# A change to a kernel

A Trainium2 kernel in raw Bass. Each change is traced through the code before it is run; then its result is given, and at the end why.

## The inputs

From the reference program:

~~~python
D_MODEL = 1024
BATCH = 1
SEQ = 512
DEPTH = 2
N_MIXERS = 2
NORM_EPS = 1e-6
MLA_HEADS = 8
MLA_Q_LORA = 384
MLA_KV_LORA = 256
MLA_NOPE = 128
MLA_ROPE = 64
MLA_V = 128
ROPE_THETA = 10000.0
ATTN_QBLOCK = 128
HG_HEADS = 8
HG_DK = D_MODEL // HG_HEADS
HG_DV = D_MODEL // HG_HEADS
HG_CHUNK = 64
PEER_HEADS = 8
PEER_NKEYS = 128
PEER_EXPERTS = PEER_NKEYS * PEER_NKEYS
PEER_QDIM = 256
PEER_HALF = PEER_QDIM // 2
PEER_TOPK = 16
PEER_TBLOCK = 128
kernel_name = 'hybrid_mla_hgrn2_peer'
_drawn_inputs = setup_inputs
def setup_inputs(seed: int = 0) -> dict:
    key = jax.random.key(seed)
    ks = jax.random.split(key, 20)
    n_a = (DEPTH + N_MIXERS - 1) // N_MIXERS
    n_b = DEPTH // N_MIXERS
    F = HG_HEADS * HG_DK
    E = HG_HEADS * HG_DV
    def nrm(k, shape, scale):
        return jax.random.normal(k, shape, jnp.float32) * scale
    def gain(k, shape):
        return 1.0 + 0.02 * jax.random.normal(k, shape, jnp.float32)
    return {
        'x': nrm(ks[0], (BATCH, SEQ, D_MODEL), 1.0),
        'positions': jnp.broadcast_to(jnp.arange(SEQ, dtype=jnp.int32), (BATCH, SEQ)),
        'ln_mix': gain(ks[1], (DEPTH, D_MODEL)),
        'ln_ffn': gain(ks[2], (DEPTH, D_MODEL)),
        'ln_final': gain(ks[3], (D_MODEL,)),
        'mla_w_in': nrm(ks[4], (n_a, D_MODEL, MLA_Q_LORA + MLA_KV_LORA + MLA_ROPE), D_MODEL ** -0.5),
        'mla_q_norm': gain(ks[5], (n_a, MLA_Q_LORA)),
        'mla_w_q_up': nrm(ks[6], (n_a, MLA_Q_LORA, MLA_HEADS * (MLA_NOPE + MLA_ROPE)), MLA_Q_LORA ** -0.5),
        'mla_kv_norm': gain(ks[7], (n_a, MLA_KV_LORA)),
        'mla_w_kv_up': nrm(ks[8], (n_a, MLA_KV_LORA, MLA_HEADS * (MLA_NOPE + MLA_V)), MLA_KV_LORA ** -0.5),
        'mla_w_out': nrm(ks[9], (n_a, MLA_HEADS * MLA_V, D_MODEL), (MLA_HEADS * MLA_V) ** -0.5),
        'hg_w_in': nrm(ks[10], (n_b, D_MODEL, 2 * F + 2 * E), D_MODEL ** -0.5),
        'hg_lb': nrm(ks[11], (DEPTH, F), 0.5),
        'hg_out_norm': gain(ks[12], (n_b, E)),
        'hg_w_out': nrm(ks[13], (n_b, E, D_MODEL), E ** -0.5),
        'peer_w_q': nrm(ks[14], (DEPTH, D_MODEL, PEER_HEADS * PEER_QDIM), D_MODEL ** -0.5),
        'peer_sub_keys': nrm(ks[15], (DEPTH, PEER_HEADS, 2, PEER_NKEYS, PEER_HALF), PEER_HALF ** -0.5),
        'peer_u': nrm(ks[16], (DEPTH, PEER_EXPERTS, D_MODEL), D_MODEL ** -0.5),
        'peer_v': nrm(ks[17], (DEPTH, PEER_EXPERTS, D_MODEL), (PEER_HEADS * PEER_TOPK) ** -0.5),
    }
def setup_inputs(seed=0):
    import zlib
    import numpy as np
    out = dict(_drawn_inputs(seed))
    spreads = {}
    factors = {'ln_mix': 3.158,
     'ln_ffn': 41.147,
     'ln_final': 9.027,
     'mla_q_norm': 8.0,
     'mla_kv_norm': 8.0,
     'hg_out_norm': 18.052}
    for name, (base, spread) in spreads.items():
        noise = np.random.default_rng([zlib.crc32(name.encode()), seed]).standard_normal(out[name].shape)
        drawn = base * np.exp(spread * noise) if base else spread * noise
        out[name] = __import__('jax').numpy.asarray(drawn.astype(out[name].dtype))
    for name, factor in factors.items():
        out[name] = (out[name] * factor).astype(out[name].dtype)
    return out
~~~

## The kernel

This version passes the check below. Parts that the changes do not touch are left out, as marked.

~~~python
from contextlib import ExitStack
import numpy as np
import concourse.bass as bass
from concourse import mybir
ALU = mybir.AluOpType
ACT = mybir.ActivationFunctionType
AX = mybir.AxisListType
F32 = mybir.dt.float32
F32R = mybir.dt.float32r
BF16 = mybir.dt.bfloat16
F16 = mybir.dt.float16
I32 = mybir.dt.int32
U32 = mybir.dt.uint32
P = 128
SEQ, DM = 512, 1024
TT = SEQ // P
KC = DM // P
HEADS = 8
EPS = 1e-6
Q_LORA, KV_LORA, NOPE, ROPE = 384, 256, 128, 64
QC, VC = Q_LORA // P, KV_LORA // P
Q_TILES = HEADS + HEADS * ROPE // P
PARTNER = [lane ^ 16 for lane in range(32)]
ATT_SCALE = float(NOPE + ROPE) ** -0.5
THETA = 10000.0
NKEYS, TOPK = 128, 16
HK = HEADS * TOPK
# ... lines 28 to 46 left out
QUADS = D // 4
# ... lines 48 to 54 left out
FIRST_DVE_LOW = 36
ROUTES_AT = 38
FIRST_QUAD, END_QUAD = 41, 118
# ... lines 58 to 62 left out
BASE, N_TILES = {}, 0
for _name, _n in STREAM:
    BASE[_name] = N_TILES
    N_TILES += _n
C_ID, C_ONE, C_IOTA, C_CAUSAL, C_INV, C_SGN, C_COLS = 0, 128, 256, 384, 512, 513, 514
G_NAMES = [("mix0", KC), ("ffn0", KC), ("mix1", KC), ("ffn1", KC), ("q", QC), ("kv", VC), ("out", KC),
           ("lb0", KC), ("lb1", KC)]
G_AT, G_COLS = {}, 0
for _name, _n in G_NAMES:
    G_AT[_name] = G_COLS
# ... lines 73 to 82 left out
def octets_at(step):
    first = [FIRST_QUAD] + [group_at(g) + 1 for g in range(QUADS // 4 - 1)]
    return [2 * g + b for g, at in enumerate(first) for b in range(2) if step == at + b]
def dots_before(tile):
    first = FIRST_DVE_LOW - RING + 1
# ... lines 88 to 98 left out
class Banks:
    def __init__(self):
        self.bank, self.before, self.ready, self.frees = {}, {}, {}, {}
        self.signals = 0
        self.count = {"act": 0, "dve": 0, "exp": 0, "state": 0, "kd": 0, "sum": 0, "spread": 0, "gate": 0}
        self.turn, self.last, self.under = {}, {}, {}
    def add(self, key, frees, tile=None, banks=tuple(range(8))):
        n = self.turn.get(banks, 0)
        self.turn[banks] = n + 1
        bank = self.bank[key] = banks[n % len(banks)]
        self.before[key] = self.last.get(bank)
        self.last[bank] = key
        if tile is None:
            self.signals += 1
            self.ready[key] = ("ps_ready", self.signals)
        else:
            self.ready[key] = ("tile_used", tile + 1)
        self.count[frees] += 1
        self.frees[key] = (frees, self.count[frees])
SPREAD_AT = {(5, 7): 0, (6, 3): 1, (6, 6): 2, (7, 3): 3}
LAST_GATE = [8 * HEADS - k for k in (12, 11, 10, 8, 6, 4, 3, 2)]
ROOTS = [(0, 4), (4, 7), (7, 8)]
# ... lines 121 to 127 left out
def recurrence():
    part = 0
    while part < KC:
        yield "gate", 0, part
        part += 1
    for n in range(8 * HEADS + 2):
        h, p = divmod(n, 8)
        if n < 8 * HEADS:
# ... lines 136 to 142 left out
            for k in range(gate_parts(h, p)):
                yield "gate", part // KC, part % KC
                part += 1
# ... lines 146 to 153 left out
    yield "spread", 4, 0
    yield "hss", HEADS - 1, 0
    yield "spread", 5, 0
    yield "spread", 6, 0
    yield "project", 2, (0, 1, 2, 3)
    yield "spread", 7, 0
def plan():
    b = Banks()
    def norm(k, banks=tuple(range(8))):
        for c in range(KC):
            b.add(("xT", k, c), "dve", None, banks)
    def eight(name, last_tile, frees, banks=tuple(range(8))):
        for n in range(8):
            b.add((name, n), frees, last_tile if n == 7 else None, banks)
    norm(0)
    for m in range(6):
        b.add(("z", m), "dve" if m == 5 else "act", BASE["z"] + m)
        if m in (3, 5):
            b.add(("zss", m // 5), "sum")
    for m in range(Q_TILES):
        end = 3 * m + 2
        last = end % 8 == 7 or m == Q_TILES - 1
        b.add(("q_up", m), "act" if m < HEADS else "dve", BASE["q_up"] + end // 8 if last else None)
    for m in range(8):
# ... lines 178 to 184 stand in the diff
    for n in range(AHEAD, 4 * HEADS + AHEAD + 1):
        if n < 4 * HEADS:
            b.add(("s", n), "exp", None, (0, 1, 2, 3))
        if AHEAD <= n < 4 * HEADS + AHEAD:
            b.add(("pT", n - AHEAD), "act", None, (4, 5))
        if n > AHEAD and (n - AHEAD) % 4 == 0:
            b.add(("o", (n - AHEAD) // 4 - 1), "dve", None, (6, 7))
    after_heads = (0, 1, 2, 3, 4, 6, 5, 7)
    eight("mla_out", BASE["mla_out"] + 7, "dve", after_heads)
    def peer(layer):
        banks = tuple(range(8)) if layer else after_heads
        norm(2 * layer + 1, banks)
        for n in range(17):
            if n < 16:
                b.add((f"pq{layer}", n), "act", BASE[f"pq{layer}"] + n, banks)
            if n >= 1:
                b.add((f"sc{layer}", n - 1), "act", None, banks)
        for n in range(2 * DENSE_T):
            if n == 0:
                b.under[layer] = [b.last[bank] for bank in range(4)]
            b.add((f"v{layer}", n), "dve", BASE[f"v{layer}"] + NKEYS - 1 if n == 2 * DENSE_T - 1 else None,
                  (4, 5, 6, 7, 0, 1))
    peer(0)
    norm(2)
    for n in range(8):
        b.add(("hg_q", n), "act", BASE["hg_q"] + n)
    for n in range(8):
        b.add(("hg_f", n), "act", BASE["hg_f"] + n)
    eight("hg_i", BASE["hg_i"] + 7, "act", (2, 3, 6, 0, 1, 4, 5, 7))
    for what, h, p in recurrence():
        if what == "a":
            b.add(("a", h, p), "dve", None, (0, 1))
        elif what == "gate":
# ... lines 218 to 225 left out
def model(nc, x, pos, consts, masks, gains, fgain, frows, mla_t, hg_t, pq_t, keys_t, u_t, u_rows, v_t, out):
    jobs = plan()
    ctx = ExitStack()
    with ctx:
# ... lines 230 to 232 left out
        def sem(name):
            if name not in sems:
                sems[name] = ctx.enter_context(nc.semaphore(name))
            return sems[name]
        acts_dram = nc.dram_tensor("acts_dram", [NKEYS, P, D], F32, kind="Internal").ap()
        gates_dram = nc.dram_tensor("gates_dram", [GG, P, HALVES, GF, HALF_TOK], F32, kind="Internal").ap()
        PS = ctx.enter_context(nc.psum_tensor("PS", [P, 8, 512], F32))
# ... lines 240 to 242 left out
        x_hi = sb("x_hi", [P, KC, SEQ], F32R)
        x_lo = sb("x_lo", [P, KC, SEQ], F32R)
# ... lines 245 to 248 left out
        gain = sb("gain", [P, G_COLS])
# ... lines 250 to 253 left out
        ident = const[:, C_ID:C_ID + P]
# ... lines 255 to 257 left out
        keep = mask[:, 0:SEQ]
        iota_pairs = mask[:, M_IOTA:M_PAIR].rearrange("p (e w) -> p e w", w=2)
        pair16 = mask[:, M_PAIR:M_COLS].rearrange("p (a w) -> p a w", w=2)
        level_mask = [mask[:, SEQ + P * n:SEQ + P * (n + 1)] for n in range(8)]
        def f32(ap):
            return ap.bitcast(F32)
# ... lines 264 to 268 left out
            names = "abcd"[:len(shape)]
            return ap.rearrange(f"p ({' '.join(names)}) -> p {' '.join(names)}", **dict(zip(names, shape)))
        zT = cut(0, 5, SEQ)
        cosT, sinT = cut(3584, SEQ), cut(4096, SEQ)
# ... lines 273 to 278 stand in the diff
        posi = tmp[:, 1, :].bitcast(I32)
        scaled = cut(22176, TT, DM)
        act_st = cut(0, RING, D)
        act_ld = cut(RING * D, RING, D)
# ... lines 283 to 290 left out
        qT = cut(9216, 2, SEQ)
# ... lines 292 to 311 left out
        gk, gq, gb, gg_, gv = (cut(4096 * n, HEADS, SEQ) for n in range(5))
        def keys_and_queries(h, m):
            both = arena[:, h * SEQ:h * SEQ + SEQ]
            return bass.AP(both.tensor, both.offset,
                           [list(both.ap[0]), [2 * m, SEQ // (2 * m)], [HEADS * SEQ + m, 2], [1, m]])
        vrec = gv.rearrange("p a b -> p (a b)").rearrange("p (t d) -> p t d", t=TT)
        R0 = 20480
        e_all, diff, xx = cut(R0, 2, SEQ), cut(R0 + 1024, 2, SEQ), cut(R0 + 2048, 2, SEQ)
        kdec, kdT = cut(R0 + 3072, SEQ), cut(R0 + 3584, TT, P)
        a_sb = cut(R0 + 4096, 2, SEQ)
        state = cut(R0 + 5120, 3, P)
        lbt = cut(26272, 4, KC)
# ... lines 324 to 326 left out
        ps_ready, tile_used = sem("ps_ready"), sem("tile_used")
# ... lines 328 to 335 left out
        row_in = [sem(f"row_in{n}") for n in range(ROWS)]
        gelu_done = sem("gelu_done")
        gate_moved = sem("gate_moved")
        gates_made = sem("gates_made")
# ... lines 340 to 345 stand in the diff
            return PS[:, jobs.bank[key], :]
        def ready(eng, key):
            name, count = jobs.ready[key]
            eng.wait_ge(sem(name), count)
        def free(ins, key):
            return ins.then_inc(freed[jobs.frees[key][0]], 1)
        def was_freed(eng, key):
            frees, count = jobs.frees[key]
            eng.wait_ge(freed[frees], count)
# ... lines 355 to 379 left out
        blocks = {
            "z": mla_t, "pq0": pq_t[0], "u0": u_t[0], "v0": v_t[0], "hg_q": hg_t, "pq1": pq_t[1],
# ... lines 382 to 385 left out
        def _(sp):
# ... lines 387 to 396 left out
            sp.dma_start(gain[:, :], gains).then_inc(sem("gain_in"), 16)
# ... lines 398 to 456 left out
        def _(pool):
            def lows(first, end):
                for n in range(first, end):
                    pool.wait_ge(hi_ready, n + 1)
                    pool.tensor_tensor(w_lo[:, n % RING, :], w_raw[:, n % RING, :], f32(w_hi[:, n % RING, :]),
                                       ALU.subtract).then_inc(pool_low, 1)
            def gather(layer, first, end):
                for k in range(first, end):
# ... lines 465 to 468 left out
                    at = row_at[:, k % HK:k % HK + 1]
# ... lines 470 to 480 left out
            def take_diff(n):
# ... lines 482 to 485 left out
                if k == 0:
                    b4 = chunked(gb[:, h, :])
                    ins = pool.tensor_tensor(chunked(d), b4[:, :, P - 1:P].broadcast_to([P, TT, P]), b4,
                                             ALU.subtract)
                else:
                    m = P >> k
                    bb = gb[:, h, :].rearrange("p (b m) -> p b m", m=2 * m)
                    ins = pool.tensor_tensor(d.rearrange("p (b m) -> p b m", m=2 * m), bb,
# ... lines 494 to 509 left out
        def _(act):
# ... lines 511 to 515 left out
            def high(n, slot, lap):
                act.wait_ge(landed[slot], lap * 16 + 16)
                if n >= RING:
                    act.wait_ge(tile_used, n - (RING - 1))
                act.activation(w_hi[:, slot, :], w_raw[:, slot, :], ACT.Copy).then_inc(hi_ready, 1)
            def next_high(n):
                if n + RING < N_TILES:
                    high(n + RING, n % RING, (n + RING) // RING)
            def square_of_resid(k, i):
# ... lines 525 to 529 left out
                act.activation(scaled[:, t, :], resid[:, t, :], ACT.Square, accum_out=stat[:, t:t + 1])\
# ... lines 531 to 538 left out
                        square_of_resid(k, i)
                    if k == 0 and i >= 1:
                        root_of_mean(k, i - 1)
                    if k >= 1:
                        root_of_mean(k, i)
# ... lines 544 to 557 stand in the diff
            act.dma_start(ident, consts[:, 0:P]).then_inc(sem("ident_in"), 16)
            act.wait_ge(sem("one_made"), 1)
            act.activation(stat[:, 12:13], stat[:, 12:13], ACT.Sqrt)
            norm(0)
            for n in range(2, RING):
                high(n, n, 0)
# ... lines 564 to 569 left out
            def latent_high(m):
                act.wait_ge(sem("latent_room"), m + 1)
                act.wait_ge(sem("latent"), m + 1)
                act.activation(x_hi[:, m, :], zT[:, m, :], ACT.Copy).then_inc(sem("latent_high"), 1)
            for m in range(5):
                if m == 3:
                    latent_root(0)
                ready(act, ("z", m))
                act.activation(qn[:, m, :], PSb(("z", m)), ACT.Square).then_inc(sem("latent_sq"), 1)
                free(act.activation(zT[:, m, :], PSb(("z", m)), ACT.Copy), ("z", m))
                if m == 2:
                    sine(0)
                next_high(BASE["z"] + m)
            for m in range(QC):
                latent_high(m)
# ... lines 585 to 590 stand in the diff
                        latent_high(k)
# ... lines 592 to 597 stand in the diff
            next_high(BASE["q_up"] + (3 * Q_TILES - 1) // 8)
# ... lines 599 to 604 stand in the diff
                ready(act, ("v_up", n))
                free(act.activation(vtok[:, n // 2, (n % 2) * 512:(n % 2) * 512 + 512],
                                    PSb(("v_up", n)), ACT.Copy), ("v_up", n))
            def exponent(n):
                w = (n % 4 + 1) * P
                act.wait_ge(sem("bias"), n + 1)
                if n >= AHEAD:
                    ready(act, ("pT", n - AHEAD))
                k = n % AHEAD
                free(act.activation(prob[:, k, 0:w], PSb(("s", n))[:, 0:w], ACT.Exp, bias=row_bias[k],
                                    scale=ATT_SCALE, accum_out=row_sum[k]), ("s", n))
            def head_high(h):
                ready(act, ("o", h))
                act.activation(x_hi[:, h, :], PSb(("o", h)), ACT.Copy).then_inc(sem("o_high"), 1)
# ... lines 619 to 628 left out
            for n in range(4 * HEADS):
                h, qt = n // 4, n % 4
                ready(act, ("pT", n))
                if qt == 0 and h >= 2:
                    ready(act, ("o", h - 2))
                free(act.activation(pT[:, h % 2, 0:qt + 1, qt * P:(qt + 1) * P],
                                    PSb(("pT", n))[:, 0:(qt + 1) * P].rearrange("p (j q) -> p j q", q=P),
                                    ACT.Copy), ("pT", n))
# ... lines 637 to 640 left out
            next_high(BASE["v_up"])
            next_high(BASE["v_up"] + 1)
# ... lines 643 to 645 left out
            def experts(layer):
                bu, bv, bq = BASE[f"u{layer}"], BASE[f"v{layer}"], BASE[f"pq{layer}"]
                if layer == 0:
                    act.sem_inc(gelu_done, 4)
                    act.sem_inc(gate_moved, 4)
# ... lines 651 to 675 left out
                def move_gates(q):
# ... lines 677 to 680 left out
                    act.activation(
                        gate_st[:, h % 2].rearrange("p g f t -> p (g f) t")[:, :, 4 * k:4 * k + 4],
                        PS[:, 4 + q % 4, :].rearrange("p (t e) -> p e t", t=4),
                        ACT.Copy, scale=1.0 / GATE_UNIT).then_inc(gate_moved, 1)
                def far_gelu_of(b):
                    part = slice(b * HK // 4, (b + 1) * HK // 4)
                    act.wait_ge(sem("dotted"), HK * layer + (b + 1) * HK // 4)
                    act.activation(far_gelu[:, part], far_act[:, part], ACT.Gelu).then_inc(sem("far_gelu"), 1)
                def product_high(c):
# ... lines 690 to 694 left out
                    act.activation(product_at(x_hi, c),
                                   product[:, c % RING, :].rearrange("p (t n) -> p t n", n=P),
                                   ACT.Copy).then_inc(sem("product_high"), 1)
# ... lines 698 to 737 left out
            def gate_tanh(h):
                ready(act, ("hg_g", h))
                act.activation(gg_[:, h, :], PSb(("hg_g", h)), ACT.Tanh, scale=0.5).then_inc(sem("gate_tanh"), 1)
# ... lines 741 to 767 left out
            def roots(b):
                first, last = ROOTS[b]
# ... lines 770 to 772 left out
            def gated_high(h):
# ... lines 774 to 776 left out
                act.activation(x_hi[:, h, :], gq[:, h, :], ACT.Copy).then_inc(sem("gated_high"), 1)
# ... lines 778 to 824 left out
            for half in range(2):
                w = slice(half * 512, half * 512 + 512)
                act.wait_ge(sem("half_done"), half + 1)
                act.activation(scaled[:, t, w], resid[:, t, w], ACT.Square, accum_out=stat[:, 13 + half:14 + half])\
# ... lines 829 to 831 left out
        def _(dve):
# ... lines 833 to 837 left out
            def wide(ap, shape, at):
                return ap.unsqueeze(at).broadcast_to(shape)
# ... lines 840 to 848 left out
            def scale_rows(k, i):
                t = tile_order(k)[i]
                reciprocal_root(k, i)
                dve.tensor_scalar(scaled[:, t, :], resid[:, t, :], stat[:, t:t + 1], None, ALU.mult)\
                   .then_inc(sem("scaled"), 1)
            def norm(k, name=None, scale=scale_rows):
                for i in range(TT + 1):
                    if i == 1 and k in (2, 4):
                        scale(k, 0)
                    if i < TT and (i or k not in (2, 4)):
                        if name is not None:
                            add_to_resid(name, tile_order(k)[i])
                        if i >= 2 or i == 1 and k not in (2, 4):
                            scale(k, i - 1)
                        mean_square(k, i)
                    if i == TT:
# ... lines 865 to 875 stand in the diff
                    part = resid[:, t, (n % 2) * 512:(n % 2) * 512 + 512]
                    ready(dve, (name, n))
                    free(dve.tensor_tensor(part, part, PSb((name, n)), ALU.add), (name, n))
                was_freed(dve, (name, 2 * t + 1))
                dve.sem_inc(sem("resid_done"), 1)
            dve.memset(stat[:, 12:13], 1.0).then_inc(sem("one_made"), 1)
            norm(0)
# ... lines 883 to 888 left out
            def whole_turns(n):
                chain(dve.tensor_scalar(turns, angle, INV_2PI, 0.25 * n, ALU.mult, ALU.add))
                chain(dve.tensor_scalar(turns, turns, ROUNDER, None, ALU.add))
                chain(dve.tensor_scalar(turns, turns, ROUNDER, None, ALU.subtract))
# ... lines 893 to 900 left out
            def rotate(dst, key):
                turned, ps = tmp[:, 2, :], PSb(key)
                ready(dve, key)
                chain(dve.tensor_tensor(turned, ps, sinT, ALU.mult))
                chain(dve.tensor_tensor(dst, ps, cosT, ALU.mult))
                chain(dve.stream_shuffle(ps, turned, PARTNER))
                free(dve.tensor_tensor(dst, dst, ps, ALU.add), key)
            def sum_of_squares(ms):
                total = qn[:, ms[0], :]
                for m in ms[1:]:
                    dve.wait_ge(sem("latent_sq"), m + 1)
                    ins = dve.tensor_tensor(total, total, qn[:, m, :], ALU.add)
# ... lines 913 to 915 left out
            def latent_mean(n):
                ready(dve, ("zss", n))
                if n == 0:
                    dve.wait_ge(sem("sines"), 1)
                free(dve.tensor_scalar(tmp[:, 0, :], PSb(("zss", n)), 1.0 / (Q_LORA, KV_LORA)[n], EPS,
                                       ALU.mult, ALU.add), ("zss", n))
                was_freed(dve, ("zss", n))
                dve.sem_inc(sem("latent_mean"), 1)
            def scale_latents(n, ms):
                dve.wait_ge(sem("latent_root"), n + 1)
                chain(dve.reciprocal(tmp[:, 0, :], tmp[:, 0, :]))
                for m in ms:
                    was_freed(dve, ("z", m))
                    g = G_AT["q"] + m if m < QC else G_AT["kv"] + m - QC
                    dve.scalar_tensor_tensor(zT[:, m, :], zT[:, m, :], gain[:, g:g + 1], tmp[:, 0, :],
                                             ALU.mult, ALU.mult).then_inc(sem("latent"), 1)
            def latent_lows(ms):
                for m in ms:
                    dve.wait_ge(sem("latent_high"), m + 1)
                    dve.tensor_tensor(x_lo[:, m, :], zT[:, m, :], f32(x_hi[:, m, :]), ALU.subtract)\
                       .then_inc(sem("latent_low"), 1)
            queries, values = range(QC), range(QC, QC + VC)
# ... lines 938 to 943 left out
            sum_of_squares(values)
            latent_lows(queries)
            within_turn(1)
            latent_mean(1)
# ... lines 948 to 959 stand in the diff
                ready(dve, ("s", n))
                if n >= AHEAD:
                    was_freed(dve, ("s", n - AHEAD))
                chain(dve.tensor_tensor(s[:, qt * P:(qt + 1) * P], s[:, qt * P:(qt + 1) * P], causal, ALU.add))
# ... lines 964 to 967 left out
            dve.tensor_tensor(lbt[:, 2, :], gain[:, G_AT["lb0"]:G_AT["lb0"] + KC],
                              gain[:, G_AT["lb1"]:G_AT["lb1"] + KC], ALU.max).then_inc(sem("bound"), 1)
            dve.wait_ge(sem("bound"), 1)
            both = gain[:, G_AT["lb0"]:G_AT["lb0"] + 2 * KC].rearrange("p (s k) -> p s k", s=2)
            dve.tensor_tensor(lbt[:, 0:2, :], both, wide(lbt[:, 2, :], [P, 2, KC], 1), ALU.subtract)\
# ... lines 973 to 975 left out
            def probabilities(n):
                w = (n % 4 + 1) * P
                was_freed(dve, ("s", n))
# ... lines 979 to 983 left out
            for n in range(4 * HEADS):
# ... lines 985 to 988 left out
                if n >= 6 and (n - 6) % 4 == 0:
                    h = (n - 6) // 4
                    dve.wait_ge(sem("o_high"), h + 1)
                    free(dve.tensor_tensor(x_lo[:, h, :], PSb(("o", h)), f32(x_hi[:, h, :]), ALU.subtract),
# ... lines 993 to 995 left out
            free(dve.tensor_tensor(x_lo[:, h, :], PSb(("o", h)), f32(x_hi[:, h, :]), ALU.subtract), ("o", h))
# ... lines 997 to 999 left out
            chain(dve.tensor_tensor(lbt[:, 0:2, :], lbt[:, 0:2, :], wide(lbt[:, 2, :], [P, 2, KC], 1), ALU.mult))
            chain(dve.tensor_tensor(lbt[:, 1, :], lbt[:, 0, :], lbt[:, 1, :], ALU.add))
            chain(dve.tensor_tensor(lbt[:, 1, :], lbt[:, 1, :], lbt[:, 0, :], ALU.subtract))
            chain(dve.tensor_scalar(lbt[:, 3, :], lbt[:, 1, :], -1.0, 1.0, ALU.mult, ALU.add))
            def sixteen(values, places, source, groups):
                for half in range(2):
                    part = slice(8 * half, 8 * half + 8)
# ... lines 1007 to 1015 left out
            def route(layer, t):
# ... lines 1017 to 1021 left out
                full = [P, HEADS, 8, TOPK]
# ... lines 1023 to 1046 left out
                dve.tensor_tensor(top[:, t], top[:, t], wide(gsum[:, 0:HEADS], [P, HEADS, TOPK], 2),
                                  ALU.subtract).then_inc(sem("top_less_max"), 1)
            def experts(layer):
# ... lines 1050 to 1052 left out
                dve.tensor_tensor(far_x, scaled[:, FAR, :], far_gain, ALU.mult).then_inc(sem("far_scaled"), 1)
                for n in range(16):
# ... lines 1055 to 1057 left out
                    dve.sem_inc(sem("listed"), 1)
# ... lines 1059 to 1066 left out
                dve.sem_inc(sem("routed"), 1)
# ... lines 1068 to 1074 left out
                def routes():
# ... lines 1076 to 1082 left out
                    dve.scalar_tensor_tensor(routeT[:, 3], twice(6), GATE_UNIT, routeT[:, 2],
                                             ALU.mult, ALU.subtract).then_inc(sem("routeT"), 1)
                    dve.wait_ge(sem("routeT"), layer + 1)
                def make_onehots(o):
                    if o >= 2:
                        dve.wait_ge(gates_made, 4 + QUADS * layer + 2 * (o - 1))
                    full = [P, 8, P // 2, 2]
# ... lines 1090 to 1101 left out
                def low(n):
                    dve.wait_ge(hi_ready, n + 1)
                    dve.tensor_tensor(w_lo[:, n % RING, :], w_raw[:, n % RING, :], f32(w_hi[:, n % RING, :]),
                                      ALU.subtract).then_inc(dve_low, 1)
# ... lines 1106 to 1110 left out
                def far_weights(b):
                    part = slice(b * HK // 4, (b + 1) * HK // 4)
# ... lines 1113 to 1133 left out
                def product_low(c):
                    dve.wait_ge(sem("product_high"), NKEYS * layer + c + 1)
                    dve.tensor_tensor(product_at(x_lo, c), product[:, c % RING, :].rearrange("p (t n) -> p t n", n=P),
                                      product_at(f32(x_hi), c), ALU.subtract).then_inc(sem("product_low"), 1)
                for s in range(FIRST_DVE_LOW - RING + 1, 2 * NKEYS):
# ... lines 1139 to 1156 left out
                    if s == NKEYS + FAR_STEPS:
                        dve.wait_ge(sem("far_added"), HK * (layer + 1))
                        dve.sem_inc(sem("resid_done"), 1)
# ... lines 1160 to 1212 left out
            def states(h):
# ... lines 1214 to 1218 left out
                for c in (1, 2):
                    ins = dve.scalar_tensor_tensor(state[:, c, :], state[:, c - 1, :],
# ... lines 1221 to 1237 left out
            def head_rstd(b):
                first, last = ROOTS[b]
                dve.wait_ge(sem("head_root"), b + 1)
                dve.reciprocal(rstd[:, first:last, :], root_sq[:, first:last, :]).then_inc(sem("head_rstd"), 1)
            def gated(h):
# ... lines 1243 to 1246 left out
                dve.sem_inc(sem("gated"), 1)
# ... lines 1248 to 1298 left out
            dve.sem_inc(sem("final_free"), 1)
            def scale_half(t, half):
                w = slice(half * 512, half * 512 + 512)
# ... lines 1302 to 1316 left out
            for half in range(2):
                part = resid[:, t, half * 512:half * 512 + 512]
                ready(dve, ("v1", 2 * t + half))
                free(dve.tensor_tensor(part, part, PSb(("v1", 2 * t + half)), ALU.add), ("v1", 2 * t + half))
                was_freed(dve, ("v1", 2 * t + half))
                dve.sem_inc(sem("half_done"), 1)
# ... lines 1323 to 1334 left out
        def _(pe):
            def begin(key):
                if jobs.before[key] is not None:
                    was_freed(pe, jobs.before[key])
            def end(mm, key):
                return mm.then_inc(sem(jobs.ready[key][0]), 1)
            def three(ps, wh, wl, xh, xl, start, stop):
                pe.matmul(ps, wh, xh, start=start, stop=False)
                pe.matmul(ps, wh, xl, start=False, stop=False)
                return pe.matmul(ps, wl, xh, start=False, stop=stop)
            def across_normed(ps, slot, normed):
# ... lines 1346 to 1356 stand in the diff
            def across(ps, slot, normed=None, first=0, last=KC):
                cols = ps.shape[-1]
                if normed is not None:
                    return across_normed(ps, slot, normed)
                for kc in range(first, last):
                    w = slice(kc * P, (kc + 1) * P)
                    mm = three(ps, w_hi[:, slot, w], w_lo[:, slot, w], x_hi[:, kc, 0:cols], x_lo[:, kc, 0:cols],
                               kc == 0, kc == KC - 1)
                return mm
            def projection(name, m, normed=None):
                n = BASE[name] + m
                wait_low(pe, n)
                begin((name, m))
                end(across(PSb((name, m)), n % RING, normed if m == 0 else None), (name, m))
            def half_row(name, kcs, x_at, kc, n):
                slot, xc = (BASE[name] + kc) % RING, x_at + kc
                t, w = slice(n // 2 * P, n // 2 * P + P), slice(n % 2 * 512, n % 2 * 512 + 512)
                if kc == 0:
                    begin((name, n))
                return three(PSb((name, n)), x_hi[:, xc, t], x_lo[:, xc, t], w_hi[:, slot, w],
                             w_lo[:, slot, w], kc == 0, kc == kcs - 1)
            def token_major(name, kcs, x_at, x_wait, apart=1, first=0, early=()):
                for kc in range(first, kcs - apart):
                    wait_low(pe, BASE[name] + kc)
                    x_wait(kc)
                    for n in range(8):
                        if (kc, n) not in early:
                            mm = half_row(name, kcs, x_at, kc, n)
                    mm.then_inc(tile_used, 1)
                for t in range(TT):
                    for kc in range(kcs - apart, kcs):
# ... lines 1388 to 1390 left out
                        for n in (2 * t, 2 * t + 1):
                            mm = half_row(name, kcs, x_at, kc, n)
                            if kc == kcs - 1:
                                end(mm, (name, n))
                        if t == TT - 1 and kc < kcs - 1:
                            mm.then_inc(tile_used, 1)
            def norm(k):
                for i, t in enumerate(tile_order(k)):
                    pe.wait_ge(sem("scaled"), TT * k + i + 1)
                    for c in range(KC):
                        if i == 0:
# ... lines 1402 to 1407 stand in the diff
            norm(0)
            pe.wait_ge(sem("const_in"), 16)
            def sum_of_squares(n, ms):
                begin(("zss", n))
                pe.wait_ge(sem("latent_sum"), n + 1)
                mm = pe.matmul(PSb(("zss", n)), ones, qn[:, ms[0], :], start=True, stop=True)
                end(mm, ("zss", n))
# ... lines 1415 to 1417 left out
            begin(("z", QC))
            across(PSb(("z", QC)), (BASE["z"] + QC) % RING, None, 0, 5)
            sum_of_squares(0, range(QC))
            end(across(PSb(("z", QC)), (BASE["z"] + QC) % RING, None, 5), ("z", QC))
            projection("z", 4)
            wait_low(pe, BASE["z"] + 5)
            begin(("z", 5))
            for kc in range(KC):
                mm = across(PSb(("z", 5)), (BASE["z"] + 5) % RING, None, kc, kc + 1)
                if kc < QC + VC:
                    mm.then_inc(sem("latent_room"), 1)
            end(mm, ("z", 5))
            sum_of_squares(1, range(QC, QC + VC))
            def blocks_of(name, count, kcs, x_at):
                for m in range(count):
                    begin((name, m))
                    for kc in range(kcs):
                        b = kcs * m + kc
                        n = BASE[name] + b // 8
                        w = slice(b % 8 * P, b % 8 * P + P)
                        if name == "q_up" and m == 0:
# ... lines 1439 to 1441 left out
                        mm = three(PSb((name, m)), w_hi[:, n % RING, w], w_lo[:, n % RING, w],
                                   x_hi[:, x_at + kc, :], x_lo[:, x_at + kc, :], kc == 0, kc == kcs - 1)
                        if b % 8 == 7 and kc < kcs - 1:
                            mm.then_inc(tile_used, 1)
                    end(mm, (name, m))
            blocks_of("q_up", Q_TILES, QC, 0)
            pe.wait_ge(sem("latent_low"), QC + VC)
            blocks_of("k_up", 8, VC, QC)
            def score(n):
                h, qt = n // 4, n % 4
                w, q, part = (qt + 1) * P, slice(qt * P, qt * P + P), slice(h % 2 * 64, h % 2 * 64 + 64)
# ... lines 1453 to 1459 stand in the diff
                        wait_low(pe, BASE["v_up"] + kc)
                    for n in (2 * t, 2 * t + 1):
                        mm = half_row("v_up", VC, QC, kc, n)
                        if kc == VC - 1:
                            end(mm, ("v_up", n))
# ... lines 1465 to 1471 stand in the diff
            def out_rows(parts):
                for kc, n in parts:
                    wait_low(pe, BASE["mla_out"] + kc)
                    was_freed(pe, ("o", kc))
                    half_row("mla_out", 8, 0, kc, n)
            for n in range(AHEAD, 4 * HEADS + AHEAD + 1):
                if n < 4 * HEADS:
                    score(n)
                if AHEAD <= n < 4 * HEADS + AHEAD:
# ... lines 1481 to 1485 left out
                    begin(("pT", k))
                    for j in range(qt + 1):
                        mm = pe.transpose(PSb(("pT", k))[:, j * P:(j + 1) * P],
                                          prob[:, k % AHEAD, j * P:(j + 1) * P], ident)
                    end(mm, ("pT", k))
                if n > AHEAD and (n - AHEAD) % 4 == 0:
                    h = (n - AHEAD) // 4 - 1
                    begin(("o", h))
                    if h == 0:
                        was_freed(pe, ("v_up", 7))
                    if h == HEADS - 1:
                        out_rows([(0, 2), (0, 3)])
                    was_freed(pe, ("pT", 4 * h + 3))
                    for j in range(TT):
                        mm = pe.matmul(PSb(("o", h))[:, j * P:SEQ], vtok[:, j, h * P:(h + 1) * P],
                                       pT[:, h % 2, j, j * P:SEQ], start=j == 0, stop=j == TT - 1)
                    end(mm, ("o", h))
            token_major("mla_out", 8, 0, lambda kc: was_freed(pe, ("o", kc)), APART, 0, OUT_EARLY)
            def experts(layer):
                bu, bv, bq = BASE[f"u{layer}"], BASE[f"v{layer}"], BASE[f"pq{layer}"]
                if layer == 0:
                    pe.sem_inc(gates_made, 4)
                norm(2 * layer + 1)
                for n in range(17):
                    if n < 16:
                        key = (f"pq{layer}", n)
                        wait_low(pe, bq + n)
                        begin(key)
                        end(across(PSb(key), (bq + n) % RING, 2 * layer + 1 if n == 0 else None), key)
# ... lines 1515 to 1592 left out
            for what, h, p in recurrence():
# ... lines 1594 to 1631 left out
                elif what == "spread":
                    begin(("spread", h))
                    pe.wait_ge(sem("head_rstd"), next(b for b, (_, last) in enumerate(ROOTS) if h < last) + 1)
# ... lines 1635 to 1709 left out
def kernel(**inputs):
# ... lines 1711 to 1720 left out
    q_up = a["mla_w_q_up"][0].reshape(Q_LORA, HEADS, NOPE + ROPE)
    qr = q_up[:, :, NOPE:][:, :, paired]
# ... lines 1723 to 1751 left out
~~~

## The check

Each version is built for the chip and then run in the instruction-level simulator with its race detector on. The run must end, and the outputs must be finite and agree with the reference within bounds. A version can fail by a data race, a semaphore race, a deadlock, NaN or inf, wrong values, a read of memory that it has not written, or a refusal by the build. The simulator fills memory that was never written with NaN and refuses most reads of bytes that still belong to an earlier tile. The race detector takes semaphore waits and drains, with what follows from them, as order. Queue order serves between TensorE's matmuls and transposes, except in the row-tile case below; on another engine it does not order a compute instruction's write after an earlier compute instruction's read, whatever the distance. It also counts as data races, when nothing orders them, two engines on one PSUM bank and 32-partition quadrant, reads included; two matmuls from different row tiles of one tiling mode into one bank and quadrant; and two Pool instructions in which different Q7 cores both read or both write the same 16 partitions, the cores being counted from each operand's start partition. A wait on an engine's compute instruction covers its earlier compute instructions. Most reads of SBUF or PSUM bytes last written under another tensor's name are refused, padding included.

## Change 1, to the kernel above

~~~diff
--- before.py
+++ after.py
@@ -178,7 +178,7 @@
         end = 2 * m + 1
         b.add(("k_up", m), "act", BASE["k_up"] + end // 8 if end % 8 == 7 else None)
     for n in range(8):
-        b.add(("v_up", n), "act", BASE["v_up"] + VC - 1 if n == 7 else None, (3, 4, 5, 6, 7))
+        b.add(("v_up", n), "act", BASE["v_up"] + VC - 1 if n == 7 else None, (4, 5, 6, 7, 3))
         if n == 1:
             for k in range(AHEAD):
                 b.add(("s", k), "exp", None, (0, 1, 2, 3))
@@ -273,6 +273,7 @@
         tmp = cut(4608, 4, SEQ)
         qn, kn = cut(6656, HEADS, SEQ), cut(10752, HEADS, SEQ)
         qr, kr = cut(14848, 4, SEQ), cut(16896, SEQ)
+        QR_AT, KR_AT = (0, 2, 5, 6), 7
         vtok = cut(17408, TT, DM)
         pT = cut(21504, 2, TT, SEQ)
         prob = cut(0, AHEAD, SEQ)
@@ -340,6 +341,8 @@
         onehots = sem("onehots")
         def tile_order(k):
             return AFTER_VALUES if k in (2, 4) else tuple(range(TT))
+        def early_columns(k):
+            return slice(0, 2 * P if k == 2 else 3 * P), slice(2 * P if k == 2 else 3 * P, SEQ)
         def chunked(ap):
             return ap.rearrange("p (c t) -> p c t", t=P)
         def PSb(key):
@@ -544,14 +547,20 @@
             def norm(k, last_tile=None):
                 rstd_of_resid(k)
                 if k == 0:
-                    for n in range(2):
-                        high(n, n, 0)
+                    high(0, 0, 0)
                     act.wait_ge(sem("gain_in"), 16)
+                early, rest = early_columns(k)
+                g = G_AT[["mix0", "ffn0", "mix1", "ffn1"][k]]
+                act.wait_ge(sem("first_chunk"), k + 1)
+                act.activation(x_hi[:, 0, early], PSb(("xT", k, 0))[:, early], ACT.Copy,
+                               scale=gain[:, g:g + 1]).then_inc(sem("early_high"), 1)
+                if k == 0:
+                    high(1, 1, 0)
                 for c in range(KC):
-                    g = G_AT[["mix0", "ffn0", "mix1", "ffn1"][k]] + c
+                    w = rest if c == 0 else slice(0, SEQ)
                     ready(act, ("xT", k, c))
-                    act.activation(x_hi[:, c, :], PSb(("xT", k, c)), ACT.Copy,
-                                   scale=gain[:, g:g + 1]).then_inc(sem("x_high"), 1)
+                    act.activation(x_hi[:, c, w], PSb(("xT", k, c))[:, w], ACT.Copy,
+                                   scale=gain[:, g + c:g + c + 1]).then_inc(sem("x_high"), 1)
                 if k >= 1:
                     for n in range(last_tile - APART + 1, last_tile + 1):
                         next_high(n)
@@ -585,6 +594,13 @@
             next_high(BASE["z"] + 5)
             sine(1)
             latent_root(1)
+            def rope_high(j):
+                act.wait_ge(sem("turned"), j + 2)
+                if j == 0:
+                    ready(act, ("q_up", Q_TILES - 1))
+                at, full = (QR_AT[j], qr[:, j, :]) if j >= 0 else (KR_AT, kr)
+                act.activation(x_hi[:, at, :], full, ACT.Copy)\
+                   .then_inc(sem("rope_high"), 1)
             for m in range(Q_TILES):
                 if m == 4:
                     for k in range(QC, QC + VC):
@@ -592,6 +608,8 @@
                 if m < HEADS:
                     ready(act, ("q_up", m))
                     free(act.activation(qn[:, m, :], PSb(("q_up", m)), ACT.Copy), ("q_up", m))
+                if m in (HEADS - 1, Q_TILES - 1):
+                    rope_high(m // HEADS - 1)
                 for b in range(3 * m, 3 * m + 3):
                     if b % 8 == 7:
                         next_high(BASE["q_up"] + b // 8)
@@ -599,6 +617,8 @@
             for m in range(8):
                 ready(act, ("k_up", m))
                 free(act.activation(kn[:, m, :], PSb(("k_up", m)), ACT.Copy), ("k_up", m))
+                if m in (0, 2, 4):
+                    rope_high(1 + m // 2)
                 if m % 4 == 3:
                     next_high(BASE["k_up"] + m // 4)
             def value_rows(n):
@@ -865,11 +885,17 @@
                         scale(k, i - 1)
                 if scale is not scale_rows:
                     return
+                early, rest = early_columns(k)
+                g = G_AT[["mix0", "ffn0", "mix1", "ffn1"][k]]
+                dve.wait_ge(sem("early_high"), k + 1)
+                dve.scalar_tensor_tensor(x_lo[:, 0, early], PSb(("xT", k, 0))[:, early], gain[:, g:g + 1],
+                                         f32(x_hi[:, 0, early]), ALU.mult, ALU.subtract)\
+                   .then_inc(sem("early_low"), 1)
                 for c in range(KC):
-                    g = G_AT[["mix0", "ffn0", "mix1", "ffn1"][k]] + c
+                    w = rest if c == 0 else slice(0, SEQ)
                     dve.wait_ge(sem("x_high"), KC * k + c + 1)
-                    free(dve.scalar_tensor_tensor(x_lo[:, c, :], PSb(("xT", k, c)), gain[:, g:g + 1],
-                                                  f32(x_hi[:, c, :]), ALU.mult, ALU.subtract),
+                    free(dve.scalar_tensor_tensor(x_lo[:, c, w], PSb(("xT", k, c))[:, w], gain[:, g + c:g + c + 1],
+                                                  f32(x_hi[:, c, w]), ALU.mult, ALU.subtract),
                          ("xT", k, c))
             def add_to_resid(name, t):
                 for n in (2 * t, 2 * t + 1):
@@ -948,12 +974,21 @@
             dve.wait_ge(sem("sines"), 2)
             chain(dve.tensor_scalar(sinT, sinT, const[:, C_SGN:C_SGN + 1], None, ALU.mult))
             rotate(kr, ("z", 5))
+            was_freed(dve, ("z", 5))
+            dve.sem_inc(sem("turned"), 1)
             scale_latents(1, values)
             latent_lows(values)
+            def rope_low(j):
+                dve.wait_ge(sem("rope_high"), j + 2)
+                at, full = (QR_AT[j], qr[:, j, :]) if j >= 0 else (KR_AT, kr)
+                dve.tensor_tensor(x_lo[:, at, :], full, f32(x_hi[:, at, :]), ALU.subtract)\
+                   .then_inc(sem("rope_low"), 1)
             for j in range(4):
                 rotate(qr[:, j, :], ("q_up", HEADS + j))
-            was_freed(dve, ("q_up", Q_TILES - 1))
-            dve.sem_inc(sem("rotated"), 1)
+                was_freed(dve, ("q_up", HEADS + j))
+                dve.sem_inc(sem("turned"), 1)
+                rope_low(j - 1)
+            rope_low(3)
             def row_max(n):
                 qt = n % 4
                 s = PSb(("s", n))
@@ -1346,11 +1381,15 @@
                 for kc in range(KC + 1):
                     if kc < KC:
                         w = slice(kc * P, (kc + 1) * P)
+                        if kc == 0:
+                            pe.wait_ge(sem("early_high"), normed + 1)
                         pe.wait_ge(sem("x_high"), KC * normed + kc + 1)
                         pe.matmul(ps, w_hi[:, slot, w], x_hi[:, kc, :], start=kc == 0, stop=False)
                         pe.matmul(ps, w_lo[:, slot, w], x_hi[:, kc, :], start=False, stop=False)
                     if kc >= 1:
                         w = slice((kc - 1) * P, kc * P)
+                        if kc == 1:
+                            pe.wait_ge(sem("early_low"), normed + 1)
                         was_freed(pe, ("xT", normed, kc - 1))
                         mm = pe.matmul(ps, w_hi[:, slot, w], x_lo[:, kc - 1, :], start=False, stop=kc == KC)
                 return mm
@@ -1402,6 +1441,8 @@
                             begin(("xT", k, c))
                         mm = pe.transpose(PSb(("xT", k, c))[:, t * P:(t + 1) * P],
                                           scaled[:, t, c * P:(c + 1) * P], ident)
+                        if (i, c) == (TT - 2, 0):
+                            mm.then_inc(sem("first_chunk"), 1)
                         if i == TT - 1:
                             end(mm, ("xT", k, c))
             pe.wait_ge(sem("ident_in"), 16)
@@ -1453,7 +1494,10 @@
                 begin(("s", n))
                 s = PSb(("s", n))[:, 0:w]
                 pe.matmul(s, qn[:, h, q], kn[:, h, 0:w], start=True, stop=False)
-                end(pe.matmul(s, qr[part, h // 2, q], kr[part, 0:w], start=False, stop=True), ("s", n))
+                qs, ks = QR_AT[h // 2], KR_AT
+                pe.matmul(s, x_hi[part, qs, q], x_hi[part, ks, 0:w], start=False, stop=False)
+                pe.matmul(s, x_hi[part, qs, q], x_lo[part, ks, 0:w], start=False, stop=False)
+                end(pe.matmul(s, x_lo[part, qs, q], x_hi[part, ks, 0:w], start=False, stop=True), ("s", n))
             for t in range(TT):
                 for kc in range(VC):
                     if t == 0:
@@ -1465,7 +1509,7 @@
                     if t == TT - 1 and kc < VC - 1:
                         mm.then_inc(tile_used, 1)
                 if t == 0:
-                    pe.wait_ge(sem("rotated"), 1)
+                    pe.wait_ge(sem("rope_low"), 5)
                     was_freed(pe, ("k_up", 7))
                     for n in range(AHEAD):
                         score(n)
~~~

### Trace

1. Hunks in order.
- `v_up` banks (3,4,5,6,7) become (4,5,6,7,3).
- `QR_AT, KR_AT = (0, 2, 5, 6), 7`: chunks of `x_hi`/`x_lo` reused for the rope operands.
- `early_columns(k)`: 0:384 and 384:512, or 0:256 and 256:512 for k == 2.
- ACT `norm`: early copy out of bank ("xT",k,0) behind `first_chunk`, raising `early_high`; `high(1,1,0)` moves later; c == 0 copies `rest` only.
- ACT `rope_high(j)`: waits `turned` >= j+2, writes `x_hi[:, at]`, raises `rope_high`; called in the `q_up` and `k_up` loops.
- DVE `norm`: early low behind `early_high`, reads the same bank, raises `early_low`.
- DVE: `turned` replaces `rotated`; `rope_low` writes `x_lo[:, at]`.
- PE `across_normed`: waits on `early_high`, `early_low`.
- PE `norm`: `first_chunk` raised at (i, c) == (2, 0).
- PE `score`: the rope term becomes three matmuls on `x_hi`/`x_lo`; it waits `rope_low` >= 5.

2. PE `norm(0)` by hand. In `plan`, `norm(0)` adds ("xT",0,c) with banks range(8), so chunk c sits in bank c. `tile_order(0)` is (0,1,2,3), so t = i. Each transpose writes `PSb(("xT", k, c))[:, t * P:(t + 1) * P]` on all 128 partitions.
- i = 0: columns 0:128 of banks 0..7, after `scaled` >= 1.
- i = 1: columns 128:256.
- i = 2: columns 256:384. At c = 0, `mm.then_inc(sem("first_chunk"), 1)` gives `first_chunk` = 1.
- i = 3: `pe.wait_ge(sem("scaled"), TT * k + i + 1)`, that is `scaled` >= 4. At c = 0 the transpose writes columns 384:512 of bank 0 and `end` raises `ps_ready` to 1.
The printed loop has one other wait, `begin`, only at i == 0.

3. The ACT early copy. After `act.wait_ge(sem("first_chunk"), k + 1)` it reads `PSb(("xT", k, 0))[:, early]`, bank 0, columns 0:384, all four quadrants. Are those bytes written? Yes: i = 0, 1, 2 at c = 0 wrote them. The Trainium skill, "PSUM — Partial Sum Buffer", states that matmuls complete in program order, so the signal on the i = 2 transpose covers the two earlier ones. The operand is legal: a ScalarE read of fp32 PSUM with a [128,1] scale, behind `gain_in`.

4. Is that read ordered against the i = 3 transpose into bank 0? Two orders are possible.
- Transpose before read: ACT would need `ready(act, ("xT", k, 0))` (`ps_ready` >= 1). That wait stands in the c loop, after the early copy.
- Read before transpose: PE would need `early_high`. Its only wait on it is in `across_normed` at kc == 0, issued after the whole `norm(0)`.
- Through `scaled` >= 4: DVE raises it in `scale(k, i - 1)` at i == TT. DVE's `dve.wait_ge(sem("early_high"), k + 1)` comes after that loop, so `scaled` = 4 carries no knowledge of the early copy. ACT's square and root that feed `scaled` are issued in `rstd_of_resid(k)`, before the early copy. A wait on them covers only earlier ACT instructions.
Neither chain exists. The columns differ (0:384 against 384:512), but the bank and all quadrants are shared. The Trainium skill, "PSUM — Partial Sum Buffer", states that a different address in the same bank and quadrant still collides, and the check counts two engines on one bank and quadrant. The pair is unordered on every schedule, in the first norm.

5. The DVE early low reads bank 0, columns 0:384, after `early_high` >= 1. That wait brings in `first_chunk` and the i = 2 transpose, not the i = 3 one, which PE issues without a wait on `early_low`. ACT's next read of bank 0, the `rest` copy at c = 0, waits only on `ps_ready` >= 1, not on `early_low`. So two more pairs are unordered on bank 0: DVE read with PE write, and DVE read with ACT read, which counts because reads are included. The DVE `rest` low waits `x_high` >= 1 and is ordered after the ACT `rest` copy.

6. Counts. `first_chunk`, `early_high` and `early_low` rise once per norm, for k = 0..3, and the waits are k+1. The final norm does not call `norm`, so it adds none. PE at kc == 0 waits `early_high` and `x_high` >= 8k+1, which together cover columns 0:512 of `x_hi[:, 0]`. At kc == 1 it waits `early_low` and the freed key, which cover `x_lo[:, 0]`. For k == 2 the order is `AFTER_VALUES`, whose definition is left out, so whether columns 0:256 are written by i = 2 cannot be read here.

7. Rope chain, ACT and DVE. Q_TILES = 8 + 512 // 128 = 12. `m in (7, 11)` calls `rope_high(-1)` and then `rope_high(0)`. The `k_up` loop at m = 0, 2, 4 calls j = 1, 2, 3. The waits on `turned` are 1, 2, 3, 4, 5.
DVE raises `turned` to 1 after `kr`, then once per rotation. `rope_low(j - 1)` waits `rope_high` >= j+1.
Is there a cycle?
- j = 1: `rope_low(0)` needs `rope_high(0)`, which needs ("q_up",11) ready. PE begins ("q_up",m) after the previous user of that bank is freed. With eight banks in rotation those users are about eight keys back, and ACT frees them before m = 7. No later DVE rotation is needed.
- `rope_high(1)` needs `turned` = 3, raised before `rope_low(0)`.
- `rope_high(2)` needs 4, raised before `rope_low(1)`.
- ("k_up",m) banks can depend on ("q_up",8..11), which DVE frees at rotations 0..3. Rotation 3 follows `rope_low(1)`, which needs only ("k_up",0) copied. Rotation 2 follows `rope_low(0)`.
Each wait points backwards along this chain, so it resolves.

8. Reuse of `x_hi`/`x_lo` chunks.
- Chunks 0 and 2 hold query latents that `q_up` reads. `rope_high(0)` waits ("q_up",11), the last such matmul, and `rope_high(1)` is issued after that wait on the same queue. The lows follow through `rope_high`.
- Chunks 5, 6 and 7 were last read by ("z",5). `turned` = 1 follows `ready(dve, ("z", 5))`.
- Chunks 3 and 4, read by `k_up` and `v_up`, are untouched.
- `head_high(h)` later overwrites `x_hi[:, h]`. Chunk 0 serves heads 0 and 1 (scores up to n = 7), chunk 2 serves n <= 15, chunk 5 n <= 23, and chunks 6 and 7 n <= 31. With ("o",h) issued at n = 4h+4+AHEAD after `score(n)`, ("o",0) follows score 7 only if AHEAD >= 3, and ("o",5) follows score 23 for any AHEAD. ("o",6) follows score 31 only if AHEAD >= 3. The value of AHEAD is left out.

9. The rope operands of `score` are float32r on both sides, 64 partitions starting at 0 or 64, the same partitions for both operands. The three rope matmuls in one score share a row tile. `rope_low` >= 5 covers all ten writes.
The `v_up` rotation gives banks 4,5,6,7,3,4,5,6. `begin` takes its wait from `jobs.before`, which `add` recomputes from the new tuple, so each reuse waits on the last user's free.

10. Weighing. Step 4 is certain on every schedule and is met in `norm(0)`, before any rope code: an ACT read and a PE write on bank 0, same quadrants, with no wait between them. The pairs in step 5 follow directly behind it. The points left open in steps 6 and 8 rest on omitted constants and would come later. The forecast is a data race, a PSUM bank conflict on ("xT",0,0).

Verdict before the run: it fails with a data race (chance of passing: 6 in 100).

### Result

The version failed with a data race.

~~~text
PsumBankConflict: PSUM bank conflict (core 0): PE WRITE(PS) and the earlier Activation READ(PS) both use PSUM bank 0, partitions 0-31, and nothing orders them: the earlier instruction is Activation instruction #12 and engine PE is only synchronized with Activation instructions through #10.
Prior Instruction I-4767 : ACT Activation wait:S[first_chunk]>=1 out=[dt.float32r@x_hi_set:[[4096, 128], [1, 384]]] in=[dt.float32@PS_set:[[4096, 128], [1, 384]], 0, dt.float32@gain_set:[[61, 128], [1, 1]], 0] func=ActivationFunctionType.Copy  update:S[early_high]++1
Current Instruction I-17412 :  PE Matmult wait:S[scaled]>=4 out=[dt.float32@PS_set+384:[[4096, 128], [1, 128]]] in=[dt.float32@const_set:[[514, 128], [1, 128]], dt.float32@arena_set+25248:[[26304, 128], [1, 128]]] start_tensor_calc=True stop_tensor_calc=True is_transpose=True tile_size=(128, 128) tile_position=(0, 0)  update:S[ps_ready]++1
~~~

## Trying a fix

Steps 4 and 5 found this: Activation instruction #12 is the early copy (columns 0:384), the PE transpose at +384 behind `scaled` >= 4 is i = 3. A wait on `early_low` before that transpose orders both early reads, and through `ps_ready` the `rest` copy.

~~~diff
--- before.py
+++ after.py
@@ -1440,4 +1440,6 @@
                         if i == 0:
                             begin(("xT", k, c))
+                        if (i, c) == (TT - 1, 0):
+                            pe.wait_ge(sem("early_low"), k + 1)
                         mm = pe.transpose(PSb(("xT", k, c))[:, t * P:(t + 1) * P],
                                           scaled[:, t, c * P:(c + 1) * P], ident)
~~~

The chain is now `first_chunk`, `early_high`, `early_low`, last transpose, `ps_ready`, `rest` copy, so bank 0 has one user at a time. No cycle: DVE raises the fourth `scaled` before waiting on `early_high`, and the early copy needs only the third tile's transpose. Each count rises once per norm. A fault hidden in the rope chunks or the early columns remains possible, since `AHEAD` and `AFTER_VALUES` are not printed; that risk is moderate. Chance of passing: 82 in 100.

The patched version passed the check.

The pass confirms that the wait orders both early reads before the last transpose; the patched version was not run on a chip. It cures the fault and keeps the early copy. It gives up overlap: all eight transposes of the last tile queue behind the early low, and only that of chunk 0 needs to. "needs only the third tile's transpose" is false: `rstd_of_resid(k)` and, at k = 0, `high(0, 0, 0)` and the wait on `gain_in` come first; none of them needs the last transpose.

## Why change 1 failed

The rule comes from the message and from the Trainium skill, "PSUM — Partial Sum Buffer": two engines on one bank and quadrant must be ordered, disjoint columns included. That page reports status 1004 and mostly wrong data for colliding readers, so a chip is exposed to both when the two overlap in time. Before the change, ACT read behind `ready(act, ("xT", k, c))`, raised by the last transpose into that bank, and DVE behind `x_high`.

The trace in hindsight. Step 4 decided it and named the reported pair. Step 7 is false in part: "ACT frees them before m = 7". The earlier bank users of ("q_up",4), ("q_up",6) and ("q_up",7) are ("zss",0), ("z",5) and ("zss",1), which DVE frees, before its four query rotations, so the conclusion stands. The two further pairs of step 5 were not reported in the failing run; the same wait orders both in the patched version. Steps 6 and 8 rested on left-out constants. The patched version keeps the early columns and the rope code as the change wrote them and passed, so under this check neither doubt was a fault, and the rope chain of step 7 has no deadlock.

To carry over. When a change lets ScalarE or VectorE read the finished columns of a PSUM tile early, list every remaining access by another engine to that bank and quadrant, and find the wait or drain that orders each one against the early read; disjoint columns give no protection.
